# A change to a kernel

A Trainium2 kernel in raw Bass. Each change is traced through the code before it is run; then its result is given, and at the end why.

## The inputs

From the reference program:

~~~python
D_MODEL = 1024
BATCH = 1
SEQ = 256
DEPTH = 2
MLA_HEADS = 8
MLA_NOPE = 64
MLA_ROPE = 32
MLA_V = 64
Q_LORA = 384
KV_LORA = 256
DSA_HEADS = 8
DSA_HEAD_DIM = 64
IDX_HEADS = 8
IDX_DIM = 32
TOPK_MAX = 256
D_FF = 2816
N_EXPERTS = 8
TOP_K = 2
D_FF_EXPERT = 3584
ROPE_THETA = 10000.0
Q_BLOCK = 128
NORM_EPS = 1e-5
MAX_POS_OFFSET = 1024
ALPHA = (2 * DEPTH) ** 0.25
BETA = (8 * DEPTH) ** -0.25
N_DENSE = (DEPTH + 1) // 2
N_MOE = DEPTH // 2
IN_SIZES = (
    Q_LORA,
    KV_LORA,
    MLA_ROPE,
    DSA_HEADS * DSA_HEAD_DIM,
    DSA_HEADS * DSA_HEAD_DIM,
    DSA_HEADS * DSA_HEAD_DIM,
    IDX_HEADS * IDX_DIM,
    IDX_DIM,
    IDX_HEADS,
    2 * D_MODEL,
)
D_IN = sum(IN_SIZES)
kernel_name = "hybrid_mla_dsa_deepnorm_moe"
_drawn_inputs = setup_inputs
def setup_inputs(seed: int = 0) -> dict:
    key = jax.random.key(seed)
    ks = jax.random.split(key, 24)
    def nrm(k, shape, fan_in, s=1.0):
        return jax.random.normal(k, shape, jnp.float32) * (s * fan_in ** -0.5)
    def gain(k, shape):
        return 1.0 + 0.01 * jax.random.normal(k, shape, jnp.float32)
    x = jax.random.normal(ks[0], (BATCH, SEQ, D_MODEL), jnp.float32)
    offset = jax.random.randint(ks[1], (BATCH, 1), 0, MAX_POS_OFFSET, dtype=jnp.int32)
    positions = offset + jnp.arange(SEQ, dtype=jnp.int32)[None, :]
    return {
        "x": x,
        "positions": positions,
        "w_in": nrm(ks[2], (DEPTH, D_MODEL, D_IN), D_MODEL),
        "mla_q_norm": gain(ks[3], (DEPTH, Q_LORA)),
        "w_uq": nrm(ks[4], (DEPTH, Q_LORA, MLA_HEADS * (MLA_NOPE + MLA_ROPE)), Q_LORA),
        "mla_kv_norm": gain(ks[5], (DEPTH, KV_LORA)),
        "w_ukv": nrm(ks[6], (DEPTH, KV_LORA, MLA_HEADS * (MLA_NOPE + MLA_V)), KV_LORA),
        "w_o_mla": nrm(ks[7], (DEPTH, MLA_HEADS * MLA_V, D_MODEL), MLA_HEADS * MLA_V, BETA),
        "w_o_dsa": nrm(ks[8], (DEPTH, DSA_HEADS * DSA_HEAD_DIM, D_MODEL), DSA_HEADS * DSA_HEAD_DIM, BETA),
        "w_out": nrm(ks[9], (DEPTH, D_MODEL, D_MODEL), D_MODEL, BETA),
        "ln1_g": gain(ks[10], (DEPTH, D_MODEL)),
        "ln1_b": 0.01 * jax.random.normal(ks[11], (DEPTH, D_MODEL), jnp.float32),
        "ln2_g": gain(ks[12], (DEPTH, D_MODEL)),
        "ln2_b": 0.01 * jax.random.normal(ks[13], (DEPTH, D_MODEL), jnp.float32),
        "dense_w1": nrm(ks[14], (N_DENSE, D_MODEL, D_FF), D_MODEL),
        "dense_w3": nrm(ks[15], (N_DENSE, D_MODEL, D_FF), D_MODEL),
        "dense_w2": nrm(ks[16], (N_DENSE, D_FF, D_MODEL), D_FF, BETA),
        "moe_router": nrm(ks[17], (N_MOE, D_MODEL, N_EXPERTS), D_MODEL),
        "moe_w1": nrm(ks[18], (N_MOE, N_EXPERTS, D_MODEL, D_FF_EXPERT), D_MODEL),
        "moe_w3": nrm(ks[19], (N_MOE, N_EXPERTS, D_MODEL, D_FF_EXPERT), D_MODEL),
        "moe_w2": nrm(ks[20], (N_MOE, N_EXPERTS, D_FF_EXPERT, D_MODEL), D_FF_EXPERT, BETA),
    }
def setup_inputs(seed=0):
    import zlib
    import numpy as np
    out = dict(_drawn_inputs(seed))
    spreads = {}
    factors = {'mla_q_norm': 8.0, 'mla_kv_norm': 8.0, 'ln1_g': 2.971, 'ln2_g': 2.952, 'ln2_b': 3.467}
    for name, (base, spread) in spreads.items():
        noise = np.random.default_rng([zlib.crc32(name.encode()), seed]).standard_normal(out[name].shape)
        drawn = base * np.exp(spread * noise) if base else spread * noise
        out[name] = __import__('jax').numpy.asarray(drawn.astype(out[name].dtype))
    for name, factor in factors.items():
        out[name] = (out[name] * factor).astype(out[name].dtype)
    return out
~~~

## The kernel

This version passes the check below. Parts that the changes do not touch are left out, as marked.

~~~python
from contextlib import ExitStack
import concourse.bass as bass
from concourse import mybir
ALU = mybir.AluOpType
ACT = mybir.ActivationFunctionType
F32 = mybir.dt.float32
F32R = mybir.dt.float32r
I32 = mybir.dt.int32
AX_X = mybir.AxisListType.X
P = 128
D = 1024
SEQ = 256
T = SEQ // P
DEPTH = 2
KD = D // P
# ... lines 16 to 23 left out
EXPERTS = 8
D_FFE = 3584
EPS = 1e-5
ALPHA = (2 * DEPTH) ** 0.25
# ... lines 28 to 40 left out
W = 512
# ... lines 42 to 45 left out
CAP = P
MASKED = -1e30
TAKEN = -3e38
# ... lines 49 to 51 left out
UNUSED = 3e38
# ... lines 53 to 58 left out
NF = RQ + RD
UNIT = 4 * W
RAW = 7
SPLIT = 3
HEAD, REST = 0, 1
DG = len(DENSE)
# ... lines 65 to 77 left out
STREAM = mixer_units(0) + ffn_units(DG) + mixer_units(1)
JOB = ffn_units(NG)
FIRST = len(STREAM)
# ... lines 81 to 90 left out
def build(nc, a, out):
    ctx = ExitStack()
    with ctx:
        def sb(name, shape, dt=F32):
            return ctx.enter_context(nc.sbuf_tensor(name, shape, dt))
        def sem(name):
            return ctx.enter_context(nc.semaphore(name))
# ... lines 98 to 109 left out
        split = fixed("split", [P, SPLIT, 2, UNIT], F32R)
        x = fixed("x", [P, T, D])
        r_xT = region(2 * KD * SEQ * 4)
        xT = put("xT", [P, 2, KD, SEQ], r_xT, F32R)
# ... lines 114 to 116 left out
        r_att = region((2 * 5 * SEQ + 2 * W) * 4)
        cT = put("cT", [P, 2, 5, SEQ], r_att, F32R)
        ropeA = put("ropeA", [P, W], r_att + 2 * 5 * SEQ * 4)
        ropeB = put("ropeB", [P, W], r_att + (2 * 5 * SEQ + W) * 4)
# ... lines 121 to 147 left out
        o_tok = [[proj[:, t, C_DQ + m * W:C_DQ + (m + 1) * W] for t in range(T)] for m in range(2)]
        silu = put("silu", [P, T, W], r_proj)
        hid = put("hid", [P, T, W], r_proj + 4096)
        hT = put("hT", [P, 2, 4, SEQ], r_proj + 8192, F32R)
        xeT = put("xeT", [P, 2, KD, CAP], r_proj + 16384, F32R)
        y = put("y", [P, T, D], r_proj + 24576)
        oe = put("oe", [P, D], r_dT)
        pick = put("pick", [P, T, CAP], r_km)
        comb_at = put("comb_at", [P, T, CAP], r_km + 1024)
        combT = put("combT", [P, SEQ], r_km + 2048)
        slot_no = put("slot_no", [P, 2 * CAP], r_km + 3072)
        before = put("before", [P, P], r_km + 4096)
        ones = put("ones", [P, P], r_km + 4608)
        wr = put("wr", [P, KD * EXPERTS], r_km + 5120)
        wrs = put("wrs", [P, 2, KD * EXPERTS], r_km + 5376, F32R)
# ... lines 163 to 169 stand in the diff
        rope32 = fixed("rope32", [P, T, 2, ROPE])
        rope64 = fixed("rope64", [P, T, 2, DH])
        gcol = fixed("gcol", [P, DEPTH, 5])
        expo = fixed("expo", [P, 1])
        stat = fixed("stat", [P, T, 2, 6])
# ... lines 175 to 181 left out
        flags = fixed("flags", [1, 64])
        jobs = fixed("jobs", [1, 32], I32)
        assert where[0] <= nc.sbuf_usable_end
        bank = [ctx.enter_context(nc.psum_tensor(f"bank{i}", [P, W], F32)) for i in range(8)]
        landed = [sem(f"landed{i}") for i in range(RAW)]
        heads_made, rests_made = sem("unit_heads_made"), sem("unit_rests_made")
        x_in, small_in, router_in, lnp_in, out_done = (sem(n) for n in ("x_in", "small_in", "router_in", "lnp_in", "out_done"))
        half_mm, w2_tile, ya_mm, w1_half, w3_half = (sem(n) for n in ("first_halves_mm", "w2_first_tile_mm", "mla_branch_mm", "w1_first_half_mm", "w3_first_half_mm"))
        c_rest, o_rest, m_rest, x_rest, h_rest, gat_rest, wr_ready = (
            sem(n) for n in ("latents_rest", "heads_rest", "merged_rest", "x_rest", "hidden_rest", "gathered_rest", "router_split"))
        consts = sem("consts_ready")
        sin_in, trig_done, tables = sem("sin_in_ready"), sem("trig_done"), sem("rope_tables_ready")
        proj_mm, proj_ev = sem("proj_mm"), sem("proj_evacuated")
        idx_roped, dsa_roped, kr_roped, qm_roped = (sem(n) for n in ("idx_roped", "dsa_roped", "kr_roped", "qm_roped"))
        idx_tr, idx_ev, dots_mm, relu_ev, scored, selected = (
            sem(n) for n in ("idx_turned", "idx_evacuated", "dots_mm", "relu_ready", "head_scored", "keys_selected"))
        sq_done, ms_ready, rms_ready, lat_norm, c_tr, c_ev = (
            sem(n) for n in ("squares_summed", "mean_square_ready", "rms_ready", "latents_normed", "latents_turned", "latents_evacuated"))
        uq_mm, uq_ev, ukv_mm, ukv_ev, kr_put = (sem(n) for n in ("uq_mm", "uq_evacuated", "ukv_mm", "ukv_evacuated", "key_rope_placed"))
        dsa_tr, dsa_ev, mq_tr, mq_ev, mk_tr, mk_ev = (
            sem(n) for n in ("dsa_turned", "dsa_evacuated", "mla_q_turned", "mla_q_evacuated", "mla_k_turned", "mla_k_evacuated"))
        qk_mm, row_max, probs, p_tr, p_ev, pv_mm, o_ev = (
            sem(n) for n in ("qk_mm", "row_max_ready", "probs_ready", "probs_turned", "probs_evacuated", "pv_mm", "heads_normed"))
        o_tr, oT_ev, y_mm, merged, m_tr, m_ev, out_mm = (
            sem(n) for n in ("heads_turned", "heads_evacuated", "branches_mm", "merged", "merged_turned", "merged_evacuated", "out_mm"))
# ... lines 207 to 214 stand in the diff
        pool_passed = sem("pool_passed_wait")
        dve_step, act_step, pool_step = sem("dve_step"), sem("act_step"), sem("pool_step")
        def number(unit):
            return STREAM.index(unit)
        def used_up(unit):
            kind = unit[0]
            if kind in ("w1", "w3"):
                full, half = (w1_mm, w1_half) if kind == "w1" else (w3_mm, w3_half)
                return (full, T * (unit[1] + 1)) if unit[2] else (half, unit[1] + 1)
            if kind == "w2":
                return w2_mm, 2 * unit[1] + unit[2] + 1
            l = unit[1]
            if kind == "in":
                return (proj_mm, T * NCH * l + T * (unit[2] + 1)) if unit[3] else (half_mm, HALVES * l + unit[2] + 1)
            if kind == "out":
                return (out_mm, 4 * l + 2 * (unit[2] + 1)) if unit[3] else (half_mm, HALVES * l + NCH + unit[2] + 1)
            if kind == "uq":
                return uq_mm, 4 * l + 2 * (unit[2] + 1)
            if kind == "ukv":
                return ukv_mm, 4 * (l + 1)
            return (ya_mm, 2 * l + unit[2] + 1) if kind == "oa" else (y_mm, 4 * l + 2 * (unit[2] + 1))
# ... lines 236 to 245 left out
        def source(unit):
            kind = unit[0]
            if kind == "in":
                c, n = CHUNKS[unit[2]]
                return by_k(a["w_in"][unit[1]], c, n, 4 * unit[3], 4), 4, n
            if kind == "out":
                return by_k(a["w_out"][unit[1]], unit[2] * W, W, 4 * unit[3], 4), 4, W
            if kind == "uq":
                return by_k(a["w_uq"][unit[1]], unit[2] * 384, 384, 0, 3), 3, 384
            if kind == "ukv":
                return by_k(a["w_ukv"][unit[1]], 0, 2 * W, 0, 2), 2, 2 * W
            if kind in ("oa", "ob"):
                return by_k(a[{"oa": "w_o_mla", "ob": "w_o_dsa"}[kind]][unit[1]], unit[2] * W, W, 0, 4), 4, W
            c, n = DENSE[unit[1]]
# ... lines 260 to 286 stand in the diff
            n = FIRST + m
            dve.wait_ge(heads_made, PER_JOB * j + (n + 1))
            dve.tensor_tensor(split[:, n % SPLIT, REST, :], raw[:, n % RAW, :],
# ... lines 290 to 295 stand in the diff
                    crowded = eng.value_load(jobs[0:1, bass.ds(e, 1)], min_val=0, max_val=1)
                    with eng.If(crowded > 0):
                        rank = eng.value_load(jobs[0:1, bass.ds(e + EXPERTS, 1)], min_val=0, max_val=4)
                        body(rank + EXPERTS, e)
            return many
        def all_jobs(eng, job):
            job(0, True)
            with eng.Fori(1, EXPERTS) as e:
                job(e, False)
            return crowded_experts(eng, lambda j, e: job(j, False))
        @block.sync
        def _(sp):
            sp.dma_start(x[:, :, :], a["x"][0].rearrange("(t p) d -> p t d", p=P)).then_inc(x_in, 16)
            for n, unit in enumerate(STREAM):
                if n >= RAW:
                    sp.wait_ge(rests_made, n - RAW + 1)
                src, k, cols = source(unit)
                sp.dma_start(as_weights(raw[:, n % RAW, :], k, cols), src).then_inc(landed[n % RAW], 16)
            def expert_stream(j, e):
                for m, (kind, g, half) in enumerate(JOB):
                    n = FIRST + m
                    w = a["moe_" + kind][0][e]
                    src = by_k(w, half * W, W, 4 * g, 4) if kind == "w2" else by_k(w, g * W, W, 4 * half, 4)
                    sp.wait_ge(rests_made, PER_JOB * j + (n - RAW + 1))
# ... lines 320 to 326 stand in the diff
                sp.dma_start(out[0, t * P:(t + 1) * P, :], x[:, t, :]).then_inc(out_done, 16)
            sp.wait_ge(out_done, T * 16)
        def slot_constants(pool):
            pool.wait_ge(merged, 4 * DEPTH)
            pool.memset(r_list[:, :, EXPERTS:16], UNUSED).then_inc(slot_ids, 1)
            pool.memset(ones[:, :], 1.0).then_inc(slot_ids, 1)
            pool.wait_ge(slot_ids, 2)
            pool.affine_select(out=before[:, :], in_=ones[:, :], compare_op=ALU.is_gt, fill=0.0,
                               base=0, pattern=[[1, P]], channel_multiplier=-1).then_inc(slot_ids, 1)
            pool.iota(slot_no[:, :], pattern=[[1, 2 * CAP]], base=0, channel_multiplier=0,
# ... lines 337 to 343 stand in the diff
                pool.tensor_copy(cur[:, 0:2], r_pos[:, :, bass.ds(e, 1)].rearrange("p t n -> p (t n)"))
                pool.tensor_copy(cur[:, 2:4], r_comb[:, :, bass.ds(e, 1)].rearrange("p t n -> p (t n)")).then_inc(cur_put, 1)
                pool.wait_ge(cur_put, j + 1)
                pool.wait_ge(gat_mm, 2 * j + CREDIT)
                pool.sem_inc(pool_passed, 1)
# ... lines 349 to 353 left out
                for t in range(T):
                    ins = pool.tensor_tensor(comb_at[:, t, :], pick[:, t, :], cur[:, 2 + t:3 + t].to_broadcast([P, CAP]), ALU.mult)
                ins.then_inc(comb_put, 1)
            pool.sem_inc(comb_put, CREDIT)
            with pool.Fori(0, EXPERTS) as e:
# ... lines 359 to 361 left out
        def _(pool):
            n = [0]
            def step(ins):
                n[0] += 1
                ins.then_inc(pool_step, 1)
                pool.wait_ge(pool_step, n[0])
# ... lines 368 to 375 left out
            pool.sem_inc(consts, 1)
            for l in range(DEPTH):
                for t in range(T):
                    k = T * l + t + 1
                    pool.wait_ge(ms_ready, k)
                    pool.tensor_tensor(rms[:, t, 2:4], rms[:, t, 0:2], expo[:, :].to_broadcast([P, 2]), ALU.pow).then_inc(rms_ready, 1)
# ... lines 382 to 400 left out
        def slots_of(g):
            return slice(g % 2 * CAP, (g % 2 + 1) * CAP)
        def act_dense(act):
# ... lines 404 to 416 left out
            for m, (kind, g, half) in enumerate(ffn_units(DG)):
# ... lines 418 to 423 left out
                make_head(act, MIXER + m + SPLIT)
        def router_weights(act):
            act.wait_ge(slot_ids, 4)
            act.dma_start(wr[:, :].rearrange("p (k e) -> p k e", k=KD), a["moe_router"][0].rearrange("(k p) e -> p k e", p=P)).then_inc(router_in, 16)
            act.wait_ge(router_in, 16)
            act.copy(wrs[:, HEAD, :], wr[:, :]).then_inc(wr_ready, 1)
        def act_experts(act):
            act.wait_ge(chosen, 1)
            act.activation(r_exp, r_exp, ACT.Exp).then_inc(exp_done, 1)
            def expert_out(j, h):
                act.wait_ge(w2_mm, 2 * NG * j + (2 * (DG + NG) - 1 + h))
                act.wait_ge(sc_mm, 4 * j + CREDIT)
                act.copy(oe[:, h * W:(h + 1) * W], bank[4 + h][:, :]).then_inc(oe_ev, 1)
            def job(j, is_first):
# ... lines 438 to 451 stand in the diff
                        act.wait_ge(w1_mm, NG * j + (T * DG + g + 1))
                        act.wait_ge(hid_ev, NG * j + (T * DG + max(g - 1, 0)))
                        act.activation(silu[:, g % 2, :], bank[2 * (g % 2)][:, :], ACT.Silu).then_inc(silu_ev, 1)
                    if m + SPLIT < PER_JOB:
                        job_head(act, j, m + SPLIT)
# ... lines 457 to 464 left out
            act.sem_inc(comb_ev, CREDIT)
            act.sem_inc(oe_ev, CREDIT)
            extra = all_jobs(act, job)
            for h in range(2):
                expert_out(extra + (EXPERTS - 1), h)
        @block.scalar
        def _(act):
# ... lines 472 to 481 left out
                        act.copy(xT[:, HEAD, 4 * h:4 * h + 4, t * P:(t + 1) * P], blocks(bank[n], 4)).then_inc(x_ev, 1)
            make_head(act, 0)
            turned_x(0)
            for n in range(1, SPLIT):
                make_head(act, n)
# ... lines 487 to 494 stand in the diff
                        k = T * c + t
                        act.wait_ge(proj_mm, T * NCH * l + k + 1)
                        src, dst = bank[k % 4], proj[:, t, c0:c0 + n]
                        raw_cols = max(0, min(n, C_GA - c0))
                        if raw_cols == n:
# ... lines 500 to 519 left out
                def relus(heads):
                    for h in heads:
# ... lines 522 to 525 left out
                        act.activation(relu[:, h % 4, :], bank[4 + h % 4][:, 0:384], ACT.Relu,
                                       scale=float(IDX_HEADS * IDX_DIM) ** -0.5).then_inc(relu_ev, 1)
# ... lines 528 to 536 left out
                for m in range(2 * NCH):
                    head(m + SPLIT)
# ... lines 539 to 553 left out
                for h in range(2):
                    head(2 * NCH + h + SPLIT)
# ... lines 556 to 558 left out
                head(2 * NCH + 2 + SPLIT)
# ... lines 560 to 568 left out
                def exps(u):
                    k = 16 * l + u
                    scale = float(QK if u < 8 else DH) ** -0.5
# ... lines 572 to 595 left out
                for m in range(21, 29):
                    head(m + SPLIT)
# ... lines 598 to 612 left out
        def rest_of(dve, dst, src, done):
            return dve.tensor_tensor(dst[REST], src, dst[HEAD].bitcast(F32), ALU.subtract).then_inc(done, 1)
        def dve_dense(dve, step, layer_norm, first_half_stats, add_residual):
            def hidden(g):
                n = DENSE[g][1]
                for t in range(T):
# ... lines 619 to 623 left out
                    dve.tensor_tensor(hid[:, t, 0:n], silu[:, t, 0:n], bank[1 + 2 * t][:, 0:n], ALU.mult).then_inc(hid_ev, 1)
# ... lines 625 to 629 left out
            for m, (kind, g, half) in enumerate(ffn_units(DG)):
# ... lines 631 to 638 left out
                    first_half_stats(lambda t: add_residual(t, 0, 4 + 2 * t))
                if m < PER_DENSE - 1:
                    make_rest(dve, MIXER + m + SPLIT)
            def second_half(t):
                dve.wait_ge(*((w2_mm, 2 * DG) if t else (w2_tile, 2 * DG)))
                add_residual(t, 1, 5 + 2 * t)
# ... lines 645 to 700 stand in the diff
                    dve.wait_ge(w3_mm, NG * j + k)
                    dve.wait_ge(h_tr, NG * j + (k - (2 if g else 1)))
                    dve.tensor_tensor(hid[:, g % 2, :], silu[:, g % 2, :], bank[1 + 2 * (g % 2)][:, :], ALU.mult).then_inc(hid_ev, 1)
                def turned(g):
                    dve.wait_ge(h_ev, NG * j + (T * DG + g + 1))
                    rest_of(dve, [hT[:, i, :, slots_of(g)] for i in (HEAD, REST)], blocks(bank[6], 4), h_rest)
                for m, (kind, g, half) in enumerate(JOB):
                    if (kind, half) == ("w3", 1):
                        hidden(g)
                    if m + SPLIT < PER_JOB:
                        job_rest(dve, j, m + SPLIT)
# ... lines 712 to 715 left out
            dve.sem_inc(y_add, CREDIT)
            extra = all_jobs(dve, job)
            add_up(extra + (EXPERTS - 1))
            dve.wait_ge(y_add, 4 * extra + (4 * EXPERTS + CREDIT))
        @block.vector
        def _(dve):
            n = [0]
            def step(ins):
                n[0] += 1
                ins.then_inc(dve_step, 1)
                dve.wait_ge(dve_step, n[0])
            def angles():
# ... lines 728 to 730 left out
                for t in range(T):
                    for h in range(2):
                        ins = dve.tensor_scalar(trig[:, t, h * NF:(h + 1) * NF], invf[:, :], posf[:, t:t + 1], None, ALU.mult)
                step(ins)
                for h in range(2):
                    cols = slice(h * NF, (h + 1) * NF)
                    step(dve.tensor_scalar(turns[:, :, cols], trig[:, :, cols], 1.0 / TWO_PI, 0.25 * h, ALU.mult, ALU.add))
                step(dve.tensor_scalar(turns[:, :, :], turns[:, :, :], ROUND, None, ALU.add))
                step(dve.tensor_scalar(turns[:, :, :], turns[:, :, :], ROUND, None, ALU.subtract))
                for part in (hi, mid, lo):
                    step(dve.scalar_tensor_tensor(out=trig[:, :, :], in0=turns[:, :, :], scalar=-part, in1=trig[:, :, :],
                                                  op0=ALU.mult, op1=ALU.add))
                step(dve.tensor_scalar(trig[:, :, NF:2 * NF], trig[:, :, NF:2 * NF], HALF_PI, None, ALU.add))
                dve.tensor_scalar(trig[:, :, :], trig[:, :, :], PI_F, -PI_F, ALU.min, ALU.max).then_inc(sin_in, 1)
            def rope_tables():
                dve.wait_ge(trig_done, 1)
                for tab, f0, nf in ((rope32, 0, RQ), (rope64, RQ, RD)):
# ... lines 748 to 750 left out
                    dve.tensor_scalar(tab[:, :, 1, 0:nf], s_, -1.0, None, ALU.mult)
                    step(dve.tensor_copy(tab[:, :, 1, nf:2 * nf], s_))
            def rope(v, t, heads, d, tab, done=None):
                h2 = d // 2
                c_ = tab[:, t, 0:1, :].to_broadcast([P, heads, d])
                A = ropeA[:, 0:heads * d].rearrange("p (h d) -> p h d", h=heads)
                B = ropeB[:, 0:heads * d].rearrange("p (h d) -> p h d", h=heads)
                dve.tensor_tensor(A, v, c_, ALU.mult)
                dve.tensor_tensor(B[:, :, 0:h2], v[:, :, h2:d], tab[:, t, 1:2, 0:h2].to_broadcast([P, heads, h2]), ALU.mult)
                step(dve.tensor_tensor(B[:, :, h2:d], v[:, :, 0:h2], tab[:, t, 1:2, h2:d].to_broadcast([P, heads, h2]), ALU.mult))
                ins = dve.tensor_tensor(v, A, B, ALU.add)
# ... lines 762 to 769 left out
            def add_residual(t, h, b):
                step(dve.scalar_tensor_tensor(out=x[:, t, h * W:(h + 1) * W], in0=x[:, t, h * W:(h + 1) * W], scalar=ALPHA,
                                              in1=bank[b][:, :], op0=ALU.mult, op1=ALU.add))
            def heads_of(v, heads):
                return v.rearrange("p (h d) -> p h d", h=heads)
            def half_stats(src, t, h):
                step(dve.bn_stats(stat[:, t, h, :], src[:, t, h * W:(h + 1) * W]))
            def first_half_stats(add, src=x):
                for t in range(T):
                    add(t)
                    half_stats(src, t, 0)
            def layer_norm(k, src, second_half, turned=None):
                def statistics(t):
# ... lines 783 to 785 left out
                    dve.tensor_scalar(rstd[:, t, 0:1], mv[:, t, 1:2], EPS, None, ALU.add).then_inc(ln_var, 1)
                def centre(t):
                    dve.wait_ge(lnp_in, 32 * (k + 1))
                    step(dve.scalar_tensor_tensor(out=x[:, t, :], in0=src[:, t, :], scalar=mv[:, t, 0:1], in1=lnp[:, 0, :],
                                                  op0=ALU.subtract, op1=ALU.mult))
                def scale(t):
                    dve.wait_ge(ln_rstd, T * k + t + 1)
                    dve.scalar_tensor_tensor(out=x[:, t, :], in0=x[:, t, :], scalar=rstd[:, t, 1:2], in1=lnp[:, 1, :],
                                             op0=ALU.mult, op1=ALU.add).then_inc(ln_done, 1)
# ... lines 795 to 807 left out
            make_rest(dve, 0)
            for t in range(T):
                for h in range(2):
                    rest_x(0, t, h)
            for unit in range(1, SPLIT):
                make_rest(dve, unit)
            angles()
            dve.wait_ge(consts, 1)
# ... lines 816 to 823 stand in the diff
                        step(dve.tensor_scalar(rms[:, t, 0:1], rms[:, t, 0:1], 1.0 / Q_LORA, EPS, ALU.mult, ALU.add))
                        dve.tensor_scalar(rms[:, t, 1:2], rms[:, t, 1:2], 1.0 / KV_LORA, EPS, ALU.mult, ALU.add).then_inc(ms_ready, 1)
                def latents_normed():
                    for t in range(T):
                        dve.wait_ge(rms_ready, T * l + t + 1)
                        dve.tensor_scalar(proj[:, t, C_Q:C_KV], proj[:, t, C_Q:C_KV], rms[:, t, 2:3], None, ALU.mult)
                        dve.tensor_scalar(proj[:, t, C_KV:C_KR], proj[:, t, C_KV:C_KR], rms[:, t, 3:4], None, ALU.mult).then_inc(lat_norm, 1)
# ... lines 831 to 836 left out
                def ropes_indexer():
                    dve.wait_ge(proj_ev, T * NCH * l + 10)
                    for t in range(T):
# ... lines 840 to 842 left out
                        dve.tensor_copy(ik4, proj[:, t:t + 1, C_IK:C_IW].to_broadcast([P, 4, IDX_DIM])).then_inc(idx_roped, 1)
                def scores(heads):
                    dve.wait_ge(idx_tr, T * (l + 1))
                    for h in heads:
                        dve.wait_ge(relu_ev, IDX_HEADS * l + h + 1)
                        for t in range(T):
# ... lines 849 to 851 left out
                            ins = dve.scalar_tensor_tensor(out=score[:, t, 0:keys], in0=part, scalar=proj[:, t, C_IW + h:C_IW + h + 1],
                                                           in1=prev, op0=ALU.mult, op1=ALU.add)
                        ins.then_inc(scored, 1)
                        dve.wait_ge(scored, IDX_HEADS * l + h + 1)
                def best_keys(rounds):
                    for r in rounds:
# ... lines 858 to 860 left out
                        for t in range(T):
                            keys = (t + 1) * P
                            ins = dve.match_replace(out=score[:, t, 0:keys], in_to_replace=top8[:, t, :],
                                                    in_values=score[:, t, 0:keys], imm_value=TAKEN)
                        step(ins)
                def selection():
                    for t in range(T):
                        keys = (t + 1) * P
                        step(dve.tensor_scalar(select[:, t, 0:keys], score[:, t, 0:keys], TAKEN * 0.5, MASKED, ALU.is_gt, ALU.mult))
                        step(dve.tensor_tensor(select[:, t, 0:keys], select[:, t, 0:keys], causal[:, t, 0:keys], ALU.add))
                def latents_rest():
                    for t in range(T):
                        dve.wait_ge(c_ev, T * l + t + 1)
                        for k in range(5):
                            at = slice(t * P, (t + 1) * P)
                            ins = dve.scalar_tensor_tensor(out=cT[:, REST, k, at], in0=bank[4 + 2 * t + k // 4][:, (k % 4) * P:(k % 4 + 1) * P],
                                                           scalar=gcol[:, l, k:k + 1], in1=cT[:, HEAD, k, at].bitcast(F32),
                                                           op0=ALU.mult, op1=ALU.subtract)
                        ins.then_inc(c_rest, 1)
                R = N_SEL // 8
                for m in range(2 * NCH):
                    rest(m + SPLIT)
# ... lines 883 to 904 left out
                for t in range(T):
# ... lines 906 to 910 left out
                    dve.tensor_copy(heads_of(km[:, t, :], HEADS)[:, :, NOPE:QK],
                                    proj[:, t:t + 1, C_KR:C_DQ].to_broadcast([P, HEADS, ROPE])).then_inc(kr_put, 1)
# ... lines 913 to 920 left out
                def maxima(u):
                    k = 16 * l + u
                    mask = causal if u < 8 else select
                    scale = float(QK if u < 8 else DH) ** -0.5
# ... lines 925 to 927 left out
                    for t in range(T):
                        lo_, keys = t * P, (t + 1) * P
                        ins = dve.tensor_tensor_reduce(sm[:, u % NSM, lo_:lo_ + keys], bank[u % 2][:, lo_:lo_ + keys],
                                                       mask[:, t, 0:keys], 1.0, FLOOR, ALU.add, ALU.max, mx[:, u, t:t + 1])
                    step(ins)
                    dve.tensor_scalar(mx[:, u, :], mx[:, u, :], -scale, None, ALU.mult).then_inc(row_max, 1)
                def norm_heads(m):
                    dve.wait_ge(pv_mm, 16 * l + 8 * (m + 1))
                    for t in range(T):
                        step(dve.reciprocal(rden[:, t, :], den[:, 8 * m:8 * m + 8, t]))
                        dve.tensor_tensor(heads_of(o_tok[m][t], HEADS), heads_of(bank[4 + 2 * m + t][:, :], HEADS),
                                          rden[:, t, :].unsqueeze(2).to_broadcast([P, HEADS, VDIM]), ALU.mult).then_inc(o_ev, 1)
                for u in range(16):
                    maxima(u)
                    if u == 4:
                        rest(19 + SPLIT)
                    if u == 8:
                        rest(20 + SPLIT)
# ... lines 946 to 952 left out
                def merge(h):
                    for t in range(T):
                        ga, gb = proj[:, t, C_GA + h * W:C_GA + (h + 1) * W], proj[:, t, C_GB + h * W:C_GB + (h + 1) * W]
                        dve.wait_ge(y_mm, 4 * l + 2 * h + t + 1)
                        dve.tensor_tensor(ga, ga, bank[4 * (1 - h) + t][:, :], ALU.mult)
                        step(dve.tensor_tensor(gb, gb, bank[4 * (1 - h) + 2 + t][:, :], ALU.mult))
                        dve.tensor_tensor(ga, ga, gb, ALU.add).then_inc(merged, 1)
# ... lines 960 to 966 left out
                for m in range(21, 28):
# ... lines 968 to 971 left out
                    if (l, m) == (1, 26):
                        dve.wait_ge(wr_ready, 1)
                        dve.tensor_tensor(wrs[:, REST, :], wr[:, :], wrs[:, HEAD, :].bitcast(F32), ALU.subtract).then_inc(wr_ready, 1)
                    if m == 27:
                        first_half_stats(lambda t: out_half(t, 0))
                    rest(m + SPLIT)
# ... lines 978 to 980 left out
                        merged_rest(1)
                if l == 0:
                    layer_norm(0, x, lambda t: out_half(t, 1), 1)
                    rest(28 + SPLIT)
                    dve_dense(dve, step, layer_norm, first_half_stats, add_residual)
# ... lines 986 to 991 stand in the diff
        def product(pe, out_, act_, w, first, last):
            pe.matmul(out_, act_[REST], w[HEAD], start=first, stop=False)
            pe.matmul(out_, act_[HEAD], w[HEAD], start=False, stop=False)
            return pe.matmul(out_, act_[HEAD], w[REST], start=False, stop=last)
        def split_ready(pe, n):
            pe.wait_ge(rests_made, n + 1)
        def x_at(k, t):
            return [xT[:, i, k, t * P:(t + 1) * P] for i in (HEAD, REST)]
        def cols(w, k, c0=0, n=None):
            return [v[:, k, c0:(c0 + n if n else None)] for v in w]
        def pe_mixer(pe, l, tp, fresh_x):
            base = T * NCH * l
            def unit(*u):
                n = number(u)
                split_ready(pe, n)
                return halves(n, *source(u)[1:])
            def chunk(c, half):
                n = CHUNKS[c][1]
                w = unit("in", l, c, half)
                for t in range(T):
# ... lines 1012 to 1016 left out
                    for i in range(4):
                        ins = product(pe, bank[k % 4][:, 0:n], x_at(4 * half + i, t), cols(w, i),
# ... lines 1019 to 1060 left out
            for h in range(2):
                w = unit("uq", l, h)
                for t in range(T):
                    for i in range(3):
                        ins = product(pe, bank[4 + 2 * t + h][:, 0:384], c_at(i, t), cols(w, i), i == 0, i == 2)
# ... lines 1066 to 1141 left out
            def branch(name, m, h):
                w = unit(name, l, h)
                for t in range(T):
                    for i in range(4):
                        ins = product(pe, bank[4 * (1 - h) + 2 * m + t][:, :], [oT[:, s_, m, i, t * P:(t + 1) * P] for s_ in (HEAD, REST)],
                                      cols(w, i), i == 0, i == 3)
# ... lines 1148 to 1151 left out
            def turn_merged(h):
                for t in range(T):
                    pe.wait_ge(merged, 4 * l + 2 * h + t + 1)
                    for i in range(4):
                        ins = tp(bank[4 * (1 - h) + t][:, i * P:(i + 1) * P], proj[:, t, C_GA + h * W + i * P:C_GA + h * W + (i + 1) * P])
                    ins.then_inc(m_tr, 1)
            def out_projection(h, half):
                w = unit("out", l, h, half)
                for t in range(T):
                    for i in range(4):
                        ins = product(pe, bank[4 + 2 * (1 - h) + t][:, :], x_at(4 * half + i, t), cols(w, i),
# ... lines 1163 to 1179 left out
        def pe_dense(pe, tp, fresh_x):
# ... lines 1181 to 1186 left out
            for m, (kind, g, half) in enumerate(ffn_units(DG)):
                n = MIXER + m
                split_ready(pe, n)
                w = halves(n, *source(STREAM[n])[1:])
                n_hid = DENSE[g][1]
                if kind == "w2":
                    pe.wait_ge(h_rest, T * (g + 1))
                    for t in range(T):
                        for i in range(n_hid // P):
                            ins = product(pe, bank[4 + 2 * t + half][:, :], [hT[:, s_, i, t * P:(t + 1) * P] for s_ in (HEAD, REST)],
                                          cols(w, i), g == 0 and i == 0, g == DG - 1 and i == n_hid // P - 1)
# ... lines 1198 to 1200 left out
                else:
                    full, first_half, b = (w1_mm, w1_half, 0) if kind == "w1" else (w3_mm, w3_half, 1)
                    for t in range(T):
# ... lines 1204 to 1207 left out
                        for i in range(4):
                            ins = product(pe, bank[2 * t + b][:, 0:n_hid], x_at(4 * half + i, t), cols(w, i),
# ... lines 1210 to 1214 left out
                    if (kind, g, half) == ("w3", 0, 1):
                        turn(0)
        def pe_experts(pe, tp, fresh_x):
            pe.wait_ge(wr_ready, 2)
            w = [wrs[:, i, :].rearrange("p (k e) -> p k e", k=KD) for i in (HEAD, REST)]
# ... lines 1220 to 1236 stand in the diff
                    pe.wait_ge(oe_ev, 2 * j + (h + 1 + CREDIT))
                    for t in range(T):
                        pe.matmul(bank[SCATTER[h][t]][:, :], combT[:, t * P:(t + 1) * P], oe[:, h * W:(h + 1) * W],
                                  start=True, stop=True).then_inc(sc_mm, 1)
            def job(j, is_first):
# ... lines 1242 to 1251 left out
                if not is_first:
# ... lines 1253 to 1260 left out
                for m, (kind, g, half) in enumerate(JOB):
                    n = FIRST + m
                    w = halves(n, 4, W)
# ... lines 1264 to 1272 left out
                    if kind == "w2":
                        for i in range(4):
                            ins = product(pe, bank[4 + half][:, :], [hT[:, s_, i, slots_of(g)] for s_ in (HEAD, REST)], cols(w, i),
                                          g == 0 and i == 0, g == NG - 1 and i == 3)
                        ins.then_inc(w2_mm, 1)
                    else:
                        full, first_half, b1 = (w1_mm, w1_half, 0) if kind == "w1" else (w3_mm, w3_half, 1)
                        for i in range(4):
                            ins = product(pe, bank[2 * (g % 2) + b1][:, :], [xeT[:, s_, 4 * half + i, :] for s_ in (HEAD, REST)],
                                          cols(w, i), half == 0 and i == 0, half == 1 and i == 3)
# ... lines 1283 to 1292 left out
            for ready in (gat_mm, comb_tr, sc_mm):
                pe.sem_inc(ready, CREDIT)
            extra = all_jobs(pe, job)
            scatter(extra + (EXPERTS - 1))
        @block.tensor
        def _(pe):
# ... lines 1299 to 1334 left out
~~~

## The check

Each version is built for the chip and then run in the instruction-level simulator with its race detector on. The run must end, and the outputs must be finite and agree with the reference within bounds. A version can fail by a data race, a semaphore race, a deadlock, NaN or inf, wrong values, a read of memory that it has not written, or a refusal by the build. The simulator fills memory that was never written with NaN and refuses most reads of bytes that still belong to an earlier tile. The race detector takes semaphore waits and drains, with what follows from them, as order. Queue order serves between TensorE's matmuls and transposes, except in the row-tile case below; on another engine it does not order a compute instruction's write after an earlier compute instruction's read, whatever the distance. It also counts as data races, when nothing orders them, two engines on one PSUM bank and 32-partition quadrant, reads included; two matmuls from different row tiles of one tiling mode into one bank and quadrant; and two Pool instructions in which different Q7 cores both read or both write the same 16 partitions, the cores being counted from each operand's start partition. A wait on an engine's compute instruction covers its earlier compute instructions. Most reads of SBUF or PSUM bytes last written under another tensor's name are refused, padding included.

## Change 1, to the kernel above

~~~diff
--- before.py
+++ after.py
@@ -163,7 +163,7 @@
         small = put("small", [P, 192], r_vm)
         rt = small[:, 0:160].rearrange("p (t n) -> p t n", t=T)
         r_list, r_top, r_keys = rt[:, :, 0:16], rt[:, :, 16:24], rt[:, :, 24:32]
-        r_sel, r_exp, r_comb, r_pos, r_cnt = (rt[:, :, 32 + 8 * i:40 + 8 * i] for i in range(5))
+        r_sel, r_exp, r_comb, r_pos = (rt[:, :, 32 + 8 * i:40 + 8 * i] for i in range(4))
         r_one = rt[:, :, 72:76]
         cur = small[:, 160:164]
         ident = fixed("ident", [P, P])
@@ -207,8 +207,8 @@
         ln_var, ln_rstd, ln_done, x_tr, x_ev = (sem(n) for n in ("ln_variance", "ln_rstd", "ln_done", "x_turned", "x_evacuated"))
         w1_mm, w3_mm, silu_ev, hid_ev, h_tr, h_ev, w2_mm = (
             sem(n) for n in ("w1_mm", "w3_mm", "silu_ready", "hidden_ready", "hidden_turned", "hidden_evacuated", "w2_mm"))
-        route_mm, chosen, exp_done, pos_mm, routed = (
-            sem(n) for n in ("router_mm", "experts_chosen", "router_exp_done", "positions_mm", "routed"))
+        route_mm, chosen, exp_done, pos_mm, placed, routed = (
+            sem(n) for n in ("router_mm", "experts_chosen", "router_exp_done", "positions_mm", "places_ready", "routed"))
         slot_ids, cur_put, pick_put, comb_put = (sem(n) for n in ("slot_ids_ready", "expert_column_ready", "pick_ready", "combine_ready"))
         gat_mm, gat_ev, comb_tr, comb_ev, oe_ev, sc_mm, y_add = (
             sem(n) for n in ("gather_mm", "gather_evacuated", "combine_turned", "combine_evacuated", "expert_out_ready", "scatter_mm", "y_added"))
@@ -260,27 +260,26 @@
             if kind == "w2":
                 return by_k(a["dense_w2"][0], unit[2] * W, W, c // P, n // P), n // P, W
             return by_k(a["dense_" + kind][0], c, n, 4 * unit[2], 4), 4, n
+        def shape_of(n):
+            return source(STREAM[n])[1:] if n < FIRST else (4, W)
         def as_weights(view, k, n):
             return view[:, 0:k * n].rearrange("p (k n) -> p k n", k=k)
         def halves(n, k, cols):
             return [as_weights(split[:, n % SPLIT, i, :], k, cols) for i in (HEAD, REST)]
         def make_head(act, n):
-            unit = STREAM[n]
-            _, k, cols = source(unit)
+            k, cols = shape_of(n)
             act.wait_ge(landed[n % RAW], 16 * (n // RAW + 1))
             if n >= SPLIT:
                 act.wait_ge(*used_up(STREAM[n - SPLIT]))
             act.copy(split[:, n % SPLIT, HEAD, 0:k * cols], raw[:, n % RAW, 0:k * cols]).then_inc(heads_made, 1)
         def make_rest(dve, n):
-            _, k, cols = source(STREAM[n])
+            k, cols = shape_of(n)
             dve.wait_ge(heads_made, n + 1)
             dve.tensor_tensor(split[:, n % SPLIT, REST, 0:k * cols], raw[:, n % RAW, 0:k * cols],
                               split[:, n % SPLIT, HEAD, 0:k * cols].bitcast(F32), ALU.subtract).then_inc(rests_made, 1)
         def job_head(act, j, m):
             n = FIRST + m
             act.wait_ge(landed[n % RAW], j * (16 * PER_JOB // RAW) + 16 * (n // RAW + 1))
-            if m < SPLIT:
-                act.wait_ge(*used_up(STREAM[n - SPLIT]))
             act.wait_ge(*job_used_up(j, m - SPLIT))
             act.copy(split[:, n % SPLIT, HEAD, :], raw[:, n % RAW, :]).then_inc(heads_made, 1)
         def job_rest(dve, j, m):
@@ -290,6 +289,7 @@
                               split[:, n % SPLIT, HEAD, :].bitcast(F32), ALU.subtract).then_inc(rests_made, 1)
         block = ctx.enter_context(nc.Block())
         def crowded_experts(eng, body):
+            eng.wait_ge(routed, 1)
             many = eng.value_load(jobs[0:1, 2 * EXPERTS:2 * EXPERTS + 1], min_val=0, max_val=4)
             with eng.If(many > 0):
                 with eng.Fori(0, EXPERTS) as e:
@@ -320,7 +320,6 @@
                     sp.dma_start(as_weights(raw[:, n % RAW, :], 4, W), src).then_inc(landed[n % RAW], 16)
             with sp.Fori(0, EXPERTS) as e:
                 expert_stream(e, e)
-            sp.wait_ge(routed, 1)
             crowded_experts(sp, expert_stream)
             for t in range(T):
                 sp.wait_ge(ln_done, T * (2 * DEPTH - 1) + t + 1)
@@ -337,7 +336,7 @@
                       allow_small_or_imprecise_dtypes=True).then_inc(slot_ids, 1)
             pool.wait_ge(slot_ids, 4)
         def pool_experts(pool):
-            pool.wait_ge(routed, 1)
+            pool.wait_ge(placed, 1)
             def one_hots(j, e, half):
                 ids = slot_no[:, half * CAP:(half + 1) * CAP]
                 pool.wait_ge(comb_put, j + CREDIT)
@@ -438,14 +437,15 @@
                 def turned(g):
                     act.wait_ge(h_tr, NG * j + (T * DG + g + 1))
                     act.copy(hT[:, HEAD, :, slots_of(g)], blocks(bank[6], 4)).then_inc(h_ev, 1)
-                for h in range(2):
-                    job_head(act, j, h)
-                    if not is_first:
+                if not is_first:
+                    for h in range(2):
+                        job_head(act, j, h)
                         expert_out(j - 1, h)
                 for h in range(2):
                     act.wait_ge(gat_mm, 2 * j + (h + 1 + CREDIT))
                     act.copy(xeT[:, HEAD, 4 * h:4 * h + 4, :], blocks(bank[6 + h], 4)).then_inc(gat_ev, 1)
-                job_head(act, j, 2)
+                if not is_first:
+                    job_head(act, j, 2)
                 for m, (kind, g, half) in enumerate(JOB):
                     up_end = (kind, half) == ("w1", 1)
                     if up_end:
@@ -487,8 +487,7 @@
             for l in range(DEPTH):
                 first = LAYER * l
                 def head(m):
-                    if first + m < FIRST:
-                        make_head(act, first + m)
+                    make_head(act, first + m)
                 def chunk(c):
                     c0, n = CHUNKS[c]
                     for t in range(T):
@@ -645,56 +644,58 @@
             layer_norm(1, x, second_half, 2)
         def dve_experts(dve, step):
             dve.wait_ge(slot_ids, 4)
+            lg = bank[6][:, 0:T * EXPERTS].rearrange("p (t e) -> p t e", t=T)
+            step(dve.memset(r_keys[:, :, 2:8], UNUSED))
+            dve.wait_ge(route_mm, T)
+            step(dve.tensor_copy(r_list[:, :, 0:EXPERTS], lg))
             for t in range(T):
-                lg = bank[6 + t]
-                dve.wait_ge(route_mm, t + 1)
-                step(dve.tensor_copy(r_list[:, t, 0:EXPERTS], lg[:, 0:EXPERTS]))
-                step(dve.max(r_top[:, t, :], r_list[:, t, 0:EXPERTS]))
-                dve.tensor_copy(r_keys[:, t, 0:2], r_top[:, t, 0:2])
-                step(dve.memset(r_keys[:, t, 2:8], UNUSED))
-                step(dve.match_replace(out=r_list[:, t, :], in_to_replace=r_keys[:, t, :], in_values=r_list[:, t, :],
-                                       imm_value=TAKEN))
-                step(dve.tensor_scalar(r_sel[:, t, :], r_list[:, t, 0:EXPERTS], TAKEN * 0.5, None, ALU.is_lt))
-                step(dve.tensor_scalar(r_one[:, t, 0:1], r_top[:, t, 0:1], -1.0, None, ALU.mult))
-                step(dve.tensor_scalar(r_exp[:, t, :], lg[:, 0:EXPERTS], r_one[:, t, 0:1], None, ALU.add))
-            dve.memset(flags[:, :], 0.0).then_inc(chosen, 1)
-            dve.wait_ge(chosen, 1)
+                ins = dve.max(r_top[:, t, :], r_list[:, t, 0:EXPERTS])
+            step(ins)
+            step(dve.tensor_copy(r_keys[:, :, 0:2], r_top[:, :, 0:2]))
+            for t in range(T):
+                ins = dve.match_replace(out=r_list[:, t, :], in_to_replace=r_keys[:, t, :], in_values=r_list[:, t, :],
+                                        imm_value=TAKEN)
+            step(ins)
+            step(dve.tensor_scalar(r_sel, r_list[:, :, 0:EXPERTS], TAKEN * 0.5, None, ALU.is_lt))
+            dve.tensor_tensor(r_exp, lg, r_top[:, :, 0:1].to_broadcast([P, T, EXPERTS]), ALU.subtract).then_inc(chosen, 1)
+            step(dve.memset(flags[:, :], 0.0))
+            dve.wait_ge(pos_mm, 1)
+            pos = bank[7][:, 0:T * EXPERTS].rearrange("p (t e) -> p t e", t=T)
+            step(dve.scalar_tensor_tensor(out=r_pos, in0=pos, scalar=1.0, in1=r_sel, op0=ALU.add, op1=ALU.mult))
+            step(dve.tensor_scalar(r_pos, r_pos, -1.0, None, ALU.add))
             dve.wait_ge(exp_done, 1)
-            for t in range(T):
-                step(dve.tensor_tensor(r_exp[:, t, :], r_exp[:, t, :], r_sel[:, t, :], ALU.mult))
-                step(dve.reduce_sum(r_one[:, t, 1:2], r_exp[:, t, :], AX_X))
-                step(dve.reciprocal(r_one[:, t, 2:3], r_one[:, t, 1:2]))
-                step(dve.tensor_scalar(r_comb[:, t, :], r_exp[:, t, :], r_one[:, t, 2:3], None, ALU.mult))
-            dve.wait_ge(pos_mm, 1)
-            for t in range(T):
-                step(dve.tensor_scalar(r_pos[:, t, :], bank[6][:, t * EXPERTS:(t + 1) * EXPERTS], 1.0, None, ALU.add))
-                step(dve.tensor_tensor(r_pos[:, t, :], r_pos[:, t, :], r_sel[:, t, :], ALU.mult))
-                step(dve.tensor_scalar(r_pos[:, t, :], r_pos[:, t, :], -1.0, None, ALU.add))
+            step(dve.tensor_tensor(r_exp, r_exp, r_sel, ALU.mult))
+            step(dve.reduce_sum(r_one[:, :, 1:2], r_exp, AX_X))
+            step(dve.reciprocal(r_one[:, :, 2:3], r_one[:, :, 1:2]))
+            dve.tensor_tensor(r_comb, r_exp, r_one[:, :, 2:3].to_broadcast([P, T, EXPERTS]), ALU.mult).then_inc(placed, 1)
             E = EXPERTS
             over, s1, s2, s4 = (flags[0:1, i * 16:(i + 1) * 16] for i in range(4))
-            step(dve.tensor_scalar(over[:, E:2 * E], bank[6][0:1, 2 * E:3 * E], float(CAP), None, ALU.is_gt))
+            step(dve.tensor_scalar(over[:, E:2 * E], bank[7][0:1, 2 * E:3 * E], float(CAP), None, ALU.is_gt))
             for src, dst, by in ((over, s1, 1), (s1, s2, 2), (s2, s4, 4)):
                 step(dve.tensor_tensor(dst[:, E:2 * E], src[:, E:2 * E], src[:, E - by:2 * E - by], ALU.add))
             step(dve.tensor_copy(jobs[0:1, 0:E], over[:, E:2 * E]))
             step(dve.tensor_tensor(jobs[0:1, E:2 * E], s4[:, E:2 * E], over[:, E:2 * E], ALU.subtract))
-            dve.tensor_copy(jobs[0:1, 2 * E:2 * E + 1], s4[:, 2 * E - 1:2 * E]).then_inc(routed, 1)
-            for t in range(T):
-                step(dve.tensor_scalar(y[:, t, :], x[:, t, :], ALPHA, None, ALU.mult))
+            step(dve.tensor_copy(jobs[0:1, 2 * E:2 * E + 1], s4[:, 2 * E - 1:2 * E]))
+            dve.sem_inc(routed, 1)
             def add_up(j):
                 for h in range(2):
                     for t in range(T):
                         dve.wait_ge(sc_mm, 4 * j + (2 * h + t + 1 + CREDIT))
                         dve.tensor_tensor(y[:, t, h * W:(h + 1) * W], y[:, t, h * W:(h + 1) * W], bank[SCATTER[h][t]][:, :], ALU.add).then_inc(y_add, 1)
             def job(j, is_first):
-                for m in range(2):
-                    job_rest(dve, j, m)
+                if not is_first:
+                    for m in range(2):
+                        job_rest(dve, j, m)
                 for h in range(2):
                     dve.wait_ge(gat_ev, 2 * j + (h + 1))
                     rest_of(dve, [xeT[:, i, 4 * h:4 * h + 4, :] for i in (HEAD, REST)], blocks(bank[6 + h], 4), gat_rest)
                 if not is_first:
                     dve.wait_ge(y_add, 4 * j - 4 + CREDIT)
                     add_up(j - 1)
-                job_rest(dve, j, 2)
+                    job_rest(dve, j, 2)
+                else:
+                    for t in range(T):
+                        step(dve.tensor_scalar(y[:, t, :], x[:, t, :], ALPHA, None, ALU.mult))
                 def hidden(g):
                     k = T * DG + g + 1
                     dve.wait_ge(silu_ev, NG * j + k)
@@ -816,8 +817,7 @@
             for l in range(DEPTH):
                 first = LAYER * l
                 def rest(m):
-                    if first + m < FIRST:
-                        make_rest(dve, first + m)
+                    make_rest(dve, first + m)
                 def latents():
                     for t in range(T):
                         dve.wait_ge(sq_done, T * l + t + 1)
@@ -986,6 +986,7 @@
                     make_rest(dve, LAYER + SPLIT - 1)
                 else:
                     layer_norm(2, x, lambda t: out_half(t, 1), 3)
+                    rest(28 + SPLIT)
                     dve_experts(dve, step)
                     first_half_stats(lambda t: None, y)
                     layer_norm(3, y, lambda t: None)
@@ -1220,17 +1221,16 @@
             for t in range(T):
                 fresh_x(3, t)
                 for i in range(KD):
-                    ins = product(pe, bank[6 + t][:, 0:EXPERTS], x_at(i, t), cols(w, i), i == 0, i == KD - 1)
+                    ins = product(pe, bank[6][:, t * EXPERTS:(t + 1) * EXPERTS], x_at(i, t), cols(w, i), i == 0, i == KD - 1)
                 ins.then_inc(route_mm, 1)
             pe.wait_ge(chosen, 1)
-            b = bank[6]
+            b = bank[7]
             E = EXPERTS
             pe.matmul(b[:, 0:E], before[:, :], r_sel[:, 0, :], start=True, stop=True)
             pe.matmul(b[:, E:2 * E], ones[:, :], r_sel[:, 0, :], start=True, stop=False)
             pe.matmul(b[:, E:2 * E], before[:, :], r_sel[:, 1, :], start=False, stop=True)
             pe.matmul(b[:, 2 * E:3 * E], ones[:, :], r_sel[:, 0, :], start=True, stop=False)
             pe.matmul(b[:, 2 * E:3 * E], ones[:, :], r_sel[:, 1, :], start=False, stop=True).then_inc(pos_mm, 1)
-            pe.wait_ge(routed, 1)
             def scatter(j):
                 pe.wait_ge(comb_ev, j + (1 + CREDIT))
                 for h in range(2):
~~~

### Trace

1. The hunks, in order.
- `r_cnt` is dropped. Columns 64 to 71 of `rt` are unused and `r_one` stays at 72:76.
- A semaphore `placed` is added.
- `shape_of(n)` gives (4, W) for n >= FIRST. `make_head` and `make_rest` use it, and `job_head` loses its `used_up` wait.
- `crowded_experts` gains `eng.wait_ge(routed, 1)` and SP loses its own.
- `pool_experts` waits `placed` instead of `routed`.
- ACT's job 0 skips `job_head` 0 to 2, and `head` loses its bound.
- DVE routing is batched over t. Logits are read from bank 6 and positions from bank 7. `placed` comes before the `flags`/`jobs` work, `routed` after it. The `y` scaling moves into job 0, and `job_rest` 0 to 2 are skipped there.
- `rest` loses its bound, and `rest(28 + SPLIT)` is added for l = 1.
- PE writes both logit groups to bank 6 and positions to bank 7, and `pe.wait_ge(routed, 1)` is removed.

2. Do the three prefetched units add up? `head(m + SPLIT)` runs to m = 28. Layer 0 uses the same indices, and its unit 28 is the last of the mixer. For l = 1, m = 26, 27, 28 make FIRST, FIRST+1 and FIRST+2. DVE's loop `range(21, 28)` makes the rests of FIRST and FIRST+1, and the new `rest(28 + SPLIT)` makes FIRST+2. That is three heads and three rests, the number skipped in job 0. Thus `heads_made >= PER_JOB*j + n + 1` still holds at j = 0, m = 3. Shape (4, W) fills all of UNIT, as `job_head` did. The counts agree.

3. Can the earlier heads block ACT? `head` of FIRST waits for the use of unit m = 26, an "out" unit, and FIRST+2 waits `out_mm` 8. SP loads FIRST+m after `rests_made` n-6, which lies well behind. DVE at (1, 26) waits `wr_ready` 1, and the place of `router_weights` on ACT is left out. Suppose ACT reaches head 29 first. PE needs rests only up to index 28 for all the out units, and those were made at m = 25. Half 1 needs the merged rest of h = 1; layer 0 follows the same order with the same head and rest waits, and that rest likely precedes m = 26's `rest`. The printed lines show no cycle.

4. Is the removed `used_up` wait covered? `make_head(FIRST+m)` contains `act.wait_ge(*used_up(STREAM[n - SPLIT]))`, so slot reuse stays guarded. For j >= 1 the `job_used_up` wait remains. This closes.

5. Routing on DVE. `r_keys[:, :, 2:8]` is set and stepped, then 0:2 is copied after the stepped `max`. `r_list` 8:16 is Pool's UNUSED fill, covered by `slot_ids` 4. `match_replace` is per t and stepped. `r_sel` is stepped before the subtract that carries `chosen`. `r_exp` has one PSUM input (`lg`) and one SBUF input, which is legal. ACT's exp waits `chosen` 1, and DVE multiplies after `exp_done` 1. `reduce_sum` over the last axis of [P, 2, 8] gives [P, 2, 1]. Position is (pos + 1)*sel - 1, as before. `r_comb` carries `placed`, and `r_pos` was stepped earlier, so Pool's `cur` copies are ordered. The values hold.

6. PSUM groups on PE. The logit group t = 0 finishes in bank 6, columns 0:8, before t = 1 starts in 8:16. The Trainium skill's page on PSUM says that `first_mm` clears bits, not data, so t = 0 survives. DVE waits `route_mm` T before reading. Position groups in bank 7 are sequential, and the last matmul carries `pos_mm`. PE's writes to bank 7 wait `chosen`, while DVE's logit reads are in bank 6. No clash there.

7. `jobs` and `routed`. The final copy to `jobs[0:1, 16:17]` is inside `step(...)`, which waits for completion, and then `dve.sem_inc(routed, 1)` executes. Each engine entering `crowded_experts` waits `routed` 1 before `value_load`. The loads are ordered.

8. Who may touch bank 7 after `placed`? DVE increments `placed` on the `r_comb` multiply, and only later issues `step(dve.tensor_scalar(over[:, E:2 * E], bank[7][0:1, 2 * E:3 * E], float(CAP), None, ALU.is_gt))`. That reads bank 7, partition 0, columns 16:24. PE's job 0 gathers expert inputs into banks 6 and 7: the evacuations read `blocks(bank[6 + h], 4)` for h = 0, 1 after `gat_mm` 2j+h+1+CREDIT. So the h = 1 gather writes all 512 columns of bank 7, columns 16:24 and partition 0 among them.

9. What orders that gather after the `over` read? Before the change, `pe.wait_ge(routed, 1)` did, since `routed` followed the read, and Pool's `routed` wait did so again through the picks. Both are gone. The new chain is `r_comb` -> `placed` 1 -> Pool `cur` copies -> `cur_put` -> one-hots (`pick_put`) -> PE gather. `placed` covers DVE instructions up to `r_comb`; the `over` read comes after it in the queue.

10. Is there another edge from a later DVE instruction? PE's job 0 gather lines (1242 to 1251) are left out but unchanged. Candidate DVE semaphores at j = 0:
- `rests_made` up to FIRST+3 is now raised before `dve_experts`. Split use starts only in the `JOB` loop, after the gather.
- `gat_rest` and `y_add` are produced in or after job 0 itself. DVE waits `gat_ev` for them, so they cannot gate the first gather.
- `h_rest` and `hid_ev` at j = 0 count dense work.
- `routed` is now waited only in `crowded_experts`, after the eight experts.
- Pool's `comb_put` and `gat_mm` credits start from Pool and PE.
None lies between the `over` read and the gather, since the instructions from `over` to `routed` raise only `dve_step` and `routed`.

11. Is distance in time a defence? Pool has several instructions to run while DVE issues the `over` read at once, so values would probably be right. But between two engines the detector takes only semaphore waits and drains, with what follows from them, as order, and it counts two engines on one PSUM bank and quadrant. The Trainium skill's page on PSUM asks for a semaphore guard by bank and quadrant. The PE write and the DVE read share bank 7, quadrant 0 and even bytes. The suspicion stands.

12. Bank 6 in comparison: its last DVE read before the gather is the `r_exp` subtract, which is before `placed`. The h = 0 gather is ordered.

13. The `y` scaling in job 0 is stepped and precedes `add_up(0)` in job 1. It reads `x`, which the gather only reads as well. This closes.

14. Weighing: prefetch, routing arithmetic and job counts hold as far as printed. The one fault is the overflow-count read of bank 7 left after `placed`, with PE's `routed` wait removed. It exists on every run through job 0, before any output. The forecast is a reported data race on bank 7 between DVE's `over` read and PE's first h = 1 gather. The residual doubt is an unseen DVE-linked wait in the gather lines.

Verdict before the run: it fails with a data race (chance of passing: 10 in 100).

### Result

The version failed with a data race.

~~~text
PsumBankConflict: PSUM bank conflict (core 0): PE WRITE(bank7) and the earlier DVE READ(bank7) both use PSUM bank 7, partitions 0-31, and nothing orders them: the earlier instruction is DVE instruction #709 and engine PE is only synchronized with DVE instructions through #708.
Prior Instruction I-3905 : DVE TensorScalarPtr out=[dt.float32@flags_105_set+8:[[64, 1], [1, 8]]] in=[dt.float32@bank7_set+16:[[512, 1], [1, 8]], 128] op0=AluOpType.is_gt reverse0=False op1=AluOpType.bypass reverse1=False apply_transpose=False is_tensor_scalar_addr=False is_scalar_tensor_tensor=False is_tensor_tensor_scan=False negate_second_output=False  update:S[dve_step]++1
Current Instruction I-7915 :  PE Matmult out=[dt.float32@bank7_set:[[512, 128], [1, 128]]] in=[dt.float32@pick_83_set:[[256, 128], [1, 128]], dt.float32@x_51_set+512:[[2048, 128], [1, 128]]] start_tensor_calc=True stop_tensor_calc=False tile_size=(128, 128) tile_position=(0, 0) 
~~~

## Trying a fix

Steps 8 to 10 found this fault. I-3905, DVE #709, is the `over` read of `bank7`; I-7915 is PE's gather write; #708 is the `r_comb` multiply carrying `placed`. The read must precede that increment, which keeps `routed` off the gather's path.

~~~diff
--- before.py
+++ after.py
@@ -668,8 +668,8 @@
             step(dve.reduce_sum(r_one[:, :, 1:2], r_exp, AX_X))
             step(dve.reciprocal(r_one[:, :, 2:3], r_one[:, :, 1:2]))
-            dve.tensor_tensor(r_comb, r_exp, r_one[:, :, 2:3].to_broadcast([P, T, EXPERTS]), ALU.mult).then_inc(placed, 1)
             E = EXPERTS
             over, s1, s2, s4 = (flags[0:1, i * 16:(i + 1) * 16] for i in range(4))
             step(dve.tensor_scalar(over[:, E:2 * E], bank[7][0:1, 2 * E:3 * E], float(CAP), None, ALU.is_gt))
+            dve.tensor_tensor(r_comb, r_exp, r_one[:, :, 2:3].to_broadcast([P, T, EXPERTS]), ALU.mult).then_inc(placed, 1)
             for src, dst, by in ((over, s1, 1), (s1, s2, 2), (s2, s4, 4)):
                 step(dve.tensor_tensor(dst[:, E:2 * E], src[:, E:2 * E], src[:, E - by:2 * E - by], ALU.add))
~~~

The last bank 7 read now completes in `step` before `placed`, so Pool's wait and the picks carry it to PE's gather. Its operands are ready: `flags` was cleared in a stepped memset and `pos_mm` was waited for. The remaining flag sums and `jobs` copies touch SBUF only, and `routed` still follows them. No count changes. The left-out job lines may hide a second race with the prefetch or the moved `y` scaling, so some doubt remains. Chance of passing: 86 in 100.

The patched version passed the check.

The run confirms that placing the stepped `over` read ahead of `placed` removes the race, and nothing else surfaced in the simulator; the patched version was not run on a chip. It cures the fault and keeps the change but for one overlap: Pool's picks now also wait for that read. Restoring `pe.wait_ge(routed, 1)` would give the order too, but takes back that removal.

## Why change 1 failed

The deciding rule is in the check: two engines on one PSUM bank and quadrant need an order by semaphore waits or drains, or by what follows from them. The Trainium skill's PSUM page says that hardware neither arbitrates nor stalls, and that a real overlap raises an error and corrupts reads. Before the change the count was read from bank 6, and the `routed` waits of PE and Pool held the gather behind it. The order is missing on a chip too, but Pool's work lies between, so whether the accesses ever meet is unclear and not run.

The trace in hindsight. The forecast was right, and for the real cause; steps 8 to 10 decided it. Step 10 is wrong in one point: not all of `y_add` is produced in or after job 0, since `dve.sem_inc(y_add, CREDIT)` stands before `all_jobs` and after the `over` read. A wait on that credit before the gather would have given the order. The step also rested partly on the left-out gather lines; the message shows that no such wait is among them, as PE is synchronized with DVE only through #708. The patched version keeps the prefetch, so steps 2 to 4 are borne out in the simulator.

To carry over. When a completion signal is moved earlier and a consumer's later wait is removed, list every access to the reused PSUM bank that the producer engine still issues after the new signal, and find what orders the next access by another engine after each.
